# A change to a kernel

A Trainium2 kernel in Tile. Each change is traced through the code before it is run; then its result is given, and at the end why.

## The inputs

From the reference program:

~~~python
D_MODEL = 1024
BATCH = 1
SEQ = 256
DEPTH = 2
CONV_CH = D_MODEL // 2
CONV_WIDTH = 31
SB_HEADS = 8
SB_HEAD_DIM = 64
SB_WIDTH = SB_HEADS * SB_HEAD_DIM
Q_BLOCK = 128
EV_IN = 2 * CONV_CH + 3 * SB_WIDTH
EV_OUT_IN = CONV_CH + SB_WIDTH
LRU_WIDTH = D_MODEL
LRU_BLOCKS = 8
LRU_BLOCK_SIZE = LRU_WIDTH // LRU_BLOCKS
LRU_CONV_WIDTH = 4
LRU_C = 8.0
N_GROUPS = 4
EXPERTS_PER_GROUP = 4
N_EXPERTS = N_GROUPS * EXPERTS_PER_GROUP
TOP_K = 2
GROUP_SCORE_K = 2
D_FF_EXPERT = 512
MOE_BLOCK = 128
N_EVEN = (DEPTH + 1) // 2
N_ODD = DEPTH // 2
EPS = 1e-6
HEAD_DIM = 64
D_ATTN = 512
N_ATTN_HEADS = D_ATTN // HEAD_DIM
D_SGU = 512
N_SGU_GROUPS = 4
SGU_GROUP_DIM = D_SGU // N_SGU_GROUPS
CHUNK = 128
D_MIX = D_ATTN + D_SGU
D_IN = 3 * D_ATTN + 2 * D_SGU
D_FF = 2816
DILATED_PATTERNS = ((128, 1), (512, 4), (2048, 16))
ROPE_THETA = 500000.0
ROPE_DIM = HEAD_DIM // 4
NEG_INF = -1e30
_first_inputs = second_inputs
_narrow_inputs = second_inputs
_drawn_inputs = setup_inputs
def setup_inputs(seed=0):
    out = dict(first_inputs(seed))
    for name, value in second_inputs(seed + 1).items():
        if name != "x":
            out[name + "_2"] = value
    return out
def setup_inputs(seed=0):
    import zlib
    import numpy as np
    out = dict(_drawn_inputs(seed))
    spreads = {}
    factors = {'od_rg_b': 8.0, 'od_ig_b': 3.741}
    for name, (base, spread) in spreads.items():
        noise = np.random.default_rng([zlib.crc32(name.encode()), seed]).standard_normal(out[name].shape)
        drawn = base * np.exp(spread * noise) if base else spread * noise
        out[name] = __import__('jax').numpy.asarray(drawn.astype(out[name].dtype))
    for name, factor in factors.items():
        out[name] = (out[name] * factor).astype(out[name].dtype)
    return out
~~~

## The kernel

This version passes the check below. Parts that the changes do not touch are left out, as marked.

~~~python
import math
from contextlib import ExitStack
import numpy as np
import concourse.bass as bass
import concourse.tile as tile
from concourse import mybir
from concourse._compat import with_exitstack
import concourse._compat as _compat
def _quiet(msg, *args, **kwargs):
    pass
_compat.warn_once_per_call_stack = _quiet
_compat.log.warn_once_per_call_stack = _quiet
try:
    import concourse.bass as _b
    _b.log.warn_once_per_call_stack = _quiet
except Exception:
    pass
F32 = mybir.dt.float32
F32R = mybir.dt.float32r
I32 = mybir.dt.int32
AF = mybir.ActivationFunctionType
OP = mybir.AluOpType
AX = mybir.AxisListType
PSUM = bass.MemoryType.PSUM
P = 128
T = 256
D = 1024
KD = D // P
EPS = 1e-6
NEG = -1e30
DFF = 2816
KF = DFF // P
NRAW = 9
# ... lines 34 to 67 stand in the diff
        ("ln_b", _fm(i["ev_ln_b"][0])),
        ("q_g", np.concatenate([i["ev_q_g"][0]] * 2)[:, None]),
        ("k_g", np.concatenate([i["ev_k_g"][0]] * 2)[:, None]),
        ("cv_w", np.ascontiguousarray(i["od_conv_w"][0].T.reshape(8, P, 4).transpose(1, 0, 2)).reshape(P, 32)),
        ("cv_b", _fm(i["od_conv_b"][0])),
# ... lines 73 to 79 stand in the diff
    ]
_VEC_W = [("c", 8), ("mix_g", 16), ("ffn_g", 16), ("nf1", 16), ("nmx", 16), ("nf2", 16), ("mod_b", 96),
          ("dw_w", 124), ("dw_b", 4), ("ln_g", 4), ("ln_b", 4), ("q_g", 1), ("k_g", 1), ("cv_w", 32),
          ("cv_b", 8), ("rg_b", 8), ("ig_b", 8), ("lam", 8), ("rt_w", 128), ("sgu_b", 8), ("na", 8), ("ns", 8)]
_VOFF = {}
_o = 0
for _n, _w in _VEC_W:
    _VOFF[_n] = (_o, _w)
    _o += _w
VECN = _o
def _constants():
    r = np.arange(P)
    t = np.arange(T)
    parts = []
    def add(name, a):
        parts.append((name, np.ascontiguousarray(a.reshape(P, -1), dtype=np.float32)))
    add("ident", np.eye(P))
    add("sum4", (r[:, None] % 32 == np.arange(16)[None, :]))
    add("ones_d", np.full((P, P), 1.0 / 512))
    add("head_d", (r[:, None] // 64 == r[None, :] // 64) / 64.0)
    add("ntri", -(r[:, None] >= r[None, :]).astype(np.float32))
    add("nones", -np.ones((P, P)))
    add("ones", np.ones((P, P)))
    add("before", (r[:, None] < r[None, :]).astype(np.float32))
    add("slot", np.broadcast_to(r + 1, (P, P)))
# ... lines 105 to 128 left out
def kernel_body(ctx: ExitStack, tc: tile.TileContext, a, out, stop=None, dbg=None):
    nc = tc.nc
    V, S, G, TE = nc.vector, nc.scalar, nc.gpsimd, nc.tensor
    def pool(name, bufs=1, **kw):
        return tc.tile_pool(name=name, bufs=bufs, **kw)
    def phase(name, bufs=1):
        return tc.tile_pool(name=name, bufs=bufs, reuse_waits="tile")
    cp = ctx.enter_context(pool("const"))
    raws = [(ctx.enter_context(pool("raw", NRAW)), NRAW)]
    parts_ = [(ctx.enter_context(pool("hl", NHL)), NHL)]
    turns = {}
# ... lines 140 to 147 left out
    psT = ctx.enter_context(pool("psT", 2, space=PSUM))
    bank, open_banks = {}, ctx.enter_context(ExitStack())
# ... lines 150 to 155 left out
    banks(acc=6)
# ... lines 157 to 169 left out
        nc.sync.dma_start(rbias, bass.AP(tensor=a["router_b"].tensor, offset=a["router_b"].offset,
                                         ap=[[0, P], [1, 16]]))
# ... lines 172 to 174 left out
    def cc(name):
        o, w = _COFF[name]
        return cst[:, o:o + w]
    ident = cc("ident")
# ... lines 179 to 183 left out
    V.memset(epst, EPS)
    def shaped(t_, shape):
        n = int(np.prod(shape[1:]))
        v = t_[:, :n]
        if len(shape) == 3:
            v = v.rearrange("p (a b) -> p a b", b=shape[2])
        elif len(shape) == 4:
            v = v.rearrange("p (a b c) -> p a b c", b=shape[2], c=shape[3])
        return v
    def acc(shape=(P, 512), dt=F32, tag="acc"):
        return shaped(bank[tag].tile([P, 512], dt, name=tag, tag=tag), shape)
    def tpb(shape=(P, 512), dt=F32):
        return shaped(psT.tile([P, 512], dt, name="tp", tag="tp"), shape)
    def tok(t):
        return slice(t * P, (t + 1) * P)
    def half(h):
        return slice(h * 512, (h + 1) * 512)
    def load(ap):
# ... lines 202 to 207 stand in the diff
        with after(begin):
            S.activation(H, src, AF.Copy)
        with after(then):
            eng.tensor_tensor(L, src, H.bitcast(F32), op=OP.subtract)
    turn_of = [0]
    def loadw(ap, pool_every=0, lead=(), begin=None, then=None):
        w = load(ap)
        n, b = ap.shape[1] // 2, ap.shape[2]
        parts = []
        for i in range(2):
            H, L = [shaped(v, (P, n, b)) for v in turn_in(parts_, ("wH", "wL"))]
            turn_of[0] += 1
            split(H, L, w[:, n * i:n * i + n, :],
                  G if i in lead or pool_every and not turn_of[0] % pool_every else V, begin, then)
            parts += [(H[:, j, :], L[:, j, :]) for j in range(n)]
        return parts
    def mm3(o, aH, aL, bH, bL, start, stop):
        TE.matmul(o, aH, bH, start=start, stop=False)
        TE.matmul(o, aH, bL, start=False, stop=False)
        return TE.matmul(o, aL, bH, start=False, stop=stop)
    def kp(w):
        return w.rearrange("(k p) n -> p k n", p=P)
    def small(shape, name, dt=F32, bufs=None):
        return sm.tile([P] + list(shape), dt, name=name, tag=name, bufs=bufs)
    def rstd_of(r, ss, n):
        ms = small([1], "ms")
        V.tensor_scalar(ms, ss, 1.0 / n, EPS, op0=OP.mult, op1=OP.add)
        G.tensor_tensor(r, ms, mhalf, op=OP.pow)
# ... lines 236 to 239 left out
    cond = cp.tile([P, KD], F32, name="cond")
    S.activation(cond, vv("c"), AF.Silu)
    condb = cp.tile([P, KD, 32], F32, name="condb")
    V.tensor_copy(condb, cond.unsqueeze(2).to_broadcast([P, KD, 32]))
    early = {}
    def mod_load(layer, c, hf):
        return load(kp(a["mod_w"][layer])[:, 4 * hf:4 * hf + 4, c * 512:(c + 1) * 512])
    def mod_chunk(layer, c, begin=None):
        ps = acc()
        for hf in range(2):
            raw = early.pop((layer, c, hf), None)
            if raw is None:
                raw = mod_load(layer, c, hf)
            with after(begin):
                for j in range(4):
                    TE.matmul(ps[32 * j:32 * j + 32, :], condb[:, 4 * hf + j, :], raw[:, j, :],
                              start=hf == 0, stop=hf == 1)
        return ps
    def mod_cols(layer, part, h, col, begin=None):
        m4 = small([512], "t512")
# ... lines 260 to 266 stand in the diff
        m4 = small([512], "t512")
        j = 4 * layer + 2 * (part // 3) + h
        sel = cc("sum4")[:, j:j + 1].to_broadcast([P, P])
        pr = acc()
        S.activation(m4, mod_chunk(layer, 2 * part + h, begin), AF.Copy)
        with after(begin):
            TE.matmul(pr, sel, mrow, start=True, stop=False)
        TE.matmul(pr, sel, m4, start=False, stop=True)
        S.activation(row[:, half(h)], pr, AF.Copy)
    def gain_col(A, g, sc, h):
        hs = slice(4 * h, 4 * h + 4)
        V.scalar_tensor_tensor(A[:, hs], sc[:, hs], 1.0, g[:, hs], op0=OP.add, op1=OP.mult)
    class Next:
        def __init__(self, pl=None, gain=None, routed=False):
            self.ss, self.r = small([2, 2], "ss4"), small([2], "rs", bufs=6)
            self.gain, self.routed = gain, routed
            self.H = self.L = self.f = None
            if pl is not None:
                self.H = pl.tile([P, KD, T], F32R, name="xTH", bufs=1)
                self.L = pl.tile([P, KD, T], F32R, name="xTL", bufs=1)
        def route(self, pl, features_pool):
            self.pl = features_pool
            self.f = features_pool.tile([P, KD, T], F32, name="xT", bufs=1)
            self.xH = pl.tile([P, 2, D], F32R, name="xH", bufs=1)
            self.xL = pl.tile([P, 2, D], F32R, name="xL", bufs=1)
        def take(self, t, h):
            xt = x[:, t, half(h)]
# ... lines 294 to 300 stand in the diff
                    V.tensor_copy(self.f[:, 4 * h:4 * h + 4, tok(t)], ps)
            elif self.H is not None:
                features(xt, t, 4 * h, self.gain[:, 4 * h:4 * h + 4], self.H, self.L)
            junk = small([512], "t512")
            if t == 0 or self.H is not None or not (self.routed or h):
                S.activation(junk, xt, AF.Square, accum_out=self.ss[:, t, h:h + 1])
            else:
                V.scalar_tensor_tensor(junk, xt, 1.0, xt, op0=OP.mult, op1=OP.mult,
                                       accum_out=self.ss[:, t, h:h + 1])
            if h:
                s = small([1], "ss")
                V.tensor_add(s, self.ss[:, t, 0:1], self.ss[:, t, 1:2])
                rstd_of(self.r[:, t:t + 1], s, D)
                for hh in range(2 if self.routed else 0):
                    xn = self.pl.tile([P, 512], F32, name="xn", bufs=2)
                    S.activation(xn, x[:, t, half(hh)], AF.Copy, scale=self.r[:, t:t + 1])
                    split(self.xH[:, t, half(hh)], self.xL[:, t, half(hh)], xn, G)
    def normed(pl, r):
        xn = pl.tile([P, 2, D], F32, name="xn")
        for h in range(2):
            V.tensor_scalar(xn[:, 0, half(h)], x[:, 0, half(h)], r[:, 0:1], None, op0=OP.mult)
            S.activation(xn[:, 1, half(h)], x[:, 1, half(h)], AF.Copy, scale=r[:, 1:2])
        return xn
    def transposed(pl, xn, A):
        f = pl.tile([P, KD, T], F32, name="f")
        for k2 in range(4):
# ... lines 327 to 340 left out
    def features(src, t, k0, gain, H, L, begin=None):
        ps = tpb((P, 4, P))
# ... lines 343 to 350 left out
    def add_rows(ps, t, h, row):
        tmp = small([512], "t512")
# ... lines 353 to 356 left out
    def out_proj(w, H, L, order, add, take, first=()):
        ps = [[acc() for h in range(2)] for t in range(2)]
        n = len(order)
        def part(i, kk, t, w):
# ... lines 361 to 364 left out
        held = []
        for i, k2 in enumerate(order):
            ws = first[i] if i < len(first) else out_unit(w, k2)
# ... lines 368 to 387 left out
    def proj_f(wi, col, hH, hL, lead=((), ()), then=None, ps=None, halves=(0, 1)):
        ps = ps or [acc((P, 2, T)) for _ in range(2)]
        for hf in halves:
            ws = unit(wi, col, hf, lead=lead[hf])
# ... lines 392 to 404 left out
    def proj_t(wi, col, n, hH, hL, lead=0, between=None):
        ps = [acc((P, n)) for _ in range(2)]
        step = 2048 // n
        for u in range(KD // step):
            ws = unit(wi, col, u, lead=(0, 1) if u < lead else ()) if n == 512 else loadw(wi[:, step * u:step * (u + 1), col:col + n])
# ... lines 410 to 423 left out
    def input_features(H, L, nx, A, B, late=((), ()), between=None):
# ... lines 425 to 439 left out
    def even_mixer(nx, A, B, late, fill, nxt, ready):
        wi = kp(a["ev_in_w"][0])
        A_VAL, A_GATE, Q, K_, V_ = 0, 512, 1024, 1536, 2048
        with phase("evf") as pf, ExitStack() as inner:
# ... lines 444 to 466 left out
                gate = pp.tile([P, 4, T], F32, name="gate")
# ... lines 468 to 497 left out
            with phase("eva") as pa:
# ... lines 499 to 563 left out
                for c in range(4):
                    V.tensor_mul(cv[:, c, :], cv[:, c, :], rs)
                    last = S.activation(sq[:, c, :], cv[:, c, :], AF.Silu, bias=vv("ln_b")[:, c:c + 1],
# ... lines 567 to 577 left out
        S.activation(y_, y_, AF.Exp, scale=-1.0)
        V.tensor_scalar(s_, y_, 2.0, None, op0=OP.add)
# ... lines 580 to 587 left out
        V.scalar_tensor_tensor(pol, lam, 0.0, pol, op0=OP.min, op1=OP.add)
        V.tensor_scalar(nc8, pol, -8.0, None, op0=OP.mult)
        V.tensor_scalar(pol, pol, 8.0, None, op0=OP.mult)
        return pol, nc8
    def odd_mixer(nx, A, B, fill, nxt, ready):
        wi = kp(a["od_in_w"][0])
        c8, nc8 = lru_decay()
        with phase("odf") as pf, ExitStack() as inner:
# ... lines 596 to 628 left out
            for c in range(KD):
                p_ = acc((P, T))
                TE.matmul(p_, rgw[:, c, :], xc[:, c, :], start=True, stop=True)
                S.activation(r[:, c, :], p_, AF.Sigmoid, bias=vv("rg_b")[:, c:c + 1])
                p_ = acc((P, T))
# ... lines 634 to 640 left out
            for c in range(0, KD, 2):
# ... lines 642 to 645 left out
                last = S.activation(th[:, cs, :], th[:, cs, :], AF.Sqrt)
# ... lines 647 to 651 left out
            first = [out_unit(a["od_out_w"][0], k2) for k2 in (0, 1)[:AHEAD[1]]]
# ... lines 653 to 659 left out
            out_proj(a["od_out_w"][0], featH, featL, (0, 1, 2, 3),
                     lambda ps, t, h: add_rows(ps, t, h, g1), nxt.take, first)
    class Router:
        def __init__(self, pl, layer, A2, B2):
            self.A2, self.B2 = A2, B2
            self.w = pl.tile([P, KD, 32], F32, name="rtA")
            self.b = pl.tile([P, 16], F32, name="rtB")
            self.t = pl.tile([P, 16, KD], F32, name="rtT")
            self.sc2, self.layer = col[layer, 4], layer
        def prepare(self):
            for h in range(2):
                gain_col(self.A2, vv("ffn_g")[:, 8 * self.layer:8 * self.layer + 8], self.sc2, h)
            rt = vv("rt_w").rearrange("p (k e) -> p k e", e=16)
            G.memset(self.w[:, :, 16:], 0.0)
            V.tensor_mul(self.w[:, :, :16], rt, self.A2.unsqueeze(2).to_broadcast([P, KD, 16]))
            ps = tpb((P, 16))
            V.tensor_mul(self.t, rt.rearrange("p k e -> p e k"), self.B2.unsqueeze(1).to_broadcast([P, 16, KD]))
            V.tensor_reduce(self.b, self.t, axis=AX.X, op=OP.add)
            TE.matmul(ps, cc("ones"), self.b, start=True, stop=True)
            V.tensor_copy(self.b, ps)
    def moe(layer, nx, rt, g2, fill, logits_in):
        w1, w3, w2 = a["ex_w1"][layer], a["ex_w3"][layer], a["ex_w2"][layer]
        A2, B2, xH, xL = rt.A2, rt.B2, nx.xH, nx.xL
# ... lines 683 to 692 stand in the diff
                bj_ = b.unsqueeze(2).to_broadcast([P, n, 4, 4])
                gt, ge = [s_[:, :16 * n].rearrange("p (n i j) -> p n i j", i=4, j=4) for s_ in scratch]
                rk = m((n, 4), f"rk{n}")
                V.tensor_tensor(gt, bj_, bi_, op=OP.is_gt)
                V.tensor_tensor(ge, bj_, bi_, op=OP.is_equal)
                V.tensor_mul(ge, ge, tie.unsqueeze(1).to_broadcast([P, n, 4, 4]))
                V.tensor_add(gt, gt, ge)
                V.tensor_reduce(rk, gt, axis=AX.X, op=OP.add)
                return rk
            lg = acc((P, 2, 16))
            for t in range(2):
                ps = acc((P, P))
                for k in range(KD):
                    TE.matmul(ps[32 * (k % 4):32 * (k % 4) + 32, :], rt.w[:, k, :], nx.f[:, k, tok(t)],
# ... lines 707 to 719 stand in the diff
            hi, lo, top = m((8, 2), "hi"), m((8, 2), "lo"), m((3, 8), "top")
            V.tensor_tensor(hi, b2[:, :, :, 0], b2[:, :, :, 1], op=OP.max)
            V.tensor_tensor(lo, b2[:, :, :, 0], b2[:, :, :, 1], op=OP.min)
            V.tensor_tensor(top[:, 0, :], hi[:, :, 0], hi[:, :, 1], op=OP.max)
            V.tensor_tensor(top[:, 1, :], hi[:, :, 0], hi[:, :, 1], op=OP.min)
# ... lines 725 to 780 stand in the diff
                    for kk in range(2):
# ... lines 782 to 789 stand in the diff
                    if between and not k2:
# ... lines 791 to 847 stand in the diff
            def combine(yH, yL, ohT):
                for t in range(2):
                    for h in range(2):
                        ps = acc()
# ... lines 852 to 937 stand in the diff
            tL = pf.tile([P, KF, T], F32R, name="tL", bufs=1)
            pend = []
            def flush():
                for hm, t, c0, n in pend:
                    ps = tpb((P, n // P, P))
                    for j in range(n // P):
                        TE.transpose(ps[:, j, :], hm[:, j * P:(j + 1) * P], ident)
                    ks = slice(c0 // P, (c0 + n) // P)
                    split(tH[:, ks, tok(t)], tL[:, ks, tok(t)], ps)
                pend.clear()
            for c0 in range(0, DFF, 512):
                n = min(512, DFF - c0)
                gate = proj_t(kp(wg), c0, n, nx.H, nx.L, 0 if c0 else lead)
                up = proj_t(kp(wu), c0, n, nx.H, nx.L)
                flush()
                r = nx.r
                for t in range(2):
                    hm = pf.tile([P, 512], F32, name="hm", bufs=3)[:, :n]
                    S.activation(hm, gate[t], AF.Silu, scale=r[:, t:t + 1])
                    V.scalar_tensor_tensor(hm, up[t], r[:, t:t + 1], hm, op0=OP.mult, op1=OP.mult)
                    pend.append((hm, t, c0, n))
            flush()
            def add(ps, t, h):
                V.scalar_tensor_tensor(x[:, t, half(h)], ps, 0.5, x[:, t, half(h)], op0=OP.mult, op1=OP.add)
            out_proj(wd, tH, tL, tuple(range(KF // 2)), add, nxt.take)
    def mixer2(l, nx, nxt):
        wi = kp(a["w_in_2"][l])
        Q, K_, V_, U, G_ = 0, 512, 1024, 1536, 2048
        MIX_AT = 512
        with phase("mx") as pm:
# ... lines 968 to 979 left out
            def emit(o, t, k0, gain, begin=None):
                sq = small([512], "t512")
                ss = small([1], "ss1")
# ... lines 983 to 986 left out
            def scores(t, h4):
                ps = [acc((P, 2, T)) for _ in range(2)]
                for i in range(2):
                    for s in range(2):
                        rows = slice(64 * s, 64 * s + 64)
# ... lines 992 to 995 left out
                for s in range(2):
                    for i in range(2):
                        for part in range(2):
                            last = TE.matmul(ps[s][:, i, :], identr, lnc[part][:, t, :], start=False,
                                             stop=i == 1 and part == 1)
                return (*ps, last)
            with phase("mxq", 2) as pq:
                gated = []
                pg = proj_t(wi, G_, 512, nx.H, nx.L)
# ... lines 1005 to 1031 left out
                for col, H, L, scale in ((Q, qH, qL, 0.125), (K_, kH, kL, 1.0)):
# ... lines 1033 to 1045 left out
                    for t in range(2):
                        pt = tpb((P, 4, P))
# ... lines 1048 to 1063 left out
                def weigh(t, h4, ps, out, sums):
                    for s in range(2):
                        mx = small([2], "mx")
                        V.tensor_reduce(mx, ps[s], axis=AX.X, op=OP.max, negate=True)
                        w = pa.tile([P, 2, T], F32, name="w")
                        hd = [4 * h4 + 2 * i + s for i in range(2)]
                        for i in range(2):
                            S.activation(w[:, i, :], ps[s][:, i, :], AF.Exp, bias=mx[:, i:i + 1],
                                         accum_out=sums[:, hd[i]:hd[i] + 1])
                        pt = tpb((P, 2, 2, P))
                        for i in range(2):
                            for c in range(2):
                                TE.transpose(pt[:, i, c, :], w[:, i, tok(c)], ident)
                        wT = pa.tile([P, 2, 2, P], F32, name="wT")
                        S.activation(wT, pt, AF.Copy)
                        for i in range(2):
                            hs = slice(64 * hd[i], 64 * hd[i] + 64)
                            for c in range(2):
                                TE.matmul(out[:, hs], wT[:, i, c, :], v[:, c, hs], start=c == 0, stop=c == 1)
# ... lines 1083 to 1108 left out
        g2 = rp.tile([P, D], F32, name="g2")
# ... lines 1110 to 1112 left out
        for hf in range(2):
# ... lines 1114 to 1212 left out
~~~

## The check

Each version is built for the chip and then run in the instruction-level simulator with its race detector on. The run must end, and the outputs must be finite and agree with the reference within bounds. A version can fail by a data race, a semaphore race, a deadlock, NaN or inf, wrong values, a read of memory that it has not written, or a refusal by the build. The simulator fills memory that was never written with NaN and refuses most reads of bytes that still belong to an earlier tile. Tile gives a tile its slot at its first write; tiles of one tag take their slots in the order in which the code first writes them, while other ready work may be reordered; a deadlock over slots is found when the kernel is built. The race detector takes semaphore waits and drains, with what follows from them, as order. Queue order serves between TensorE's matmuls and transposes, except in the row-tile case below; on another engine it does not order a compute instruction's write after an earlier compute instruction's read, whatever the distance. It also counts as data races, when nothing orders them, two engines on one PSUM bank and 32-partition quadrant, reads included; two matmuls from different row tiles of one tiling mode into one bank and quadrant; and two Pool instructions in which different Q7 cores both read or both write the same 16 partitions, the cores being counted from each operand's start partition. A wait on an engine's compute instruction covers its earlier compute instructions. Most reads of SBUF or PSUM bytes last written under another tensor's name are refused, padding included.

## Change 1, to the kernel above

~~~diff
--- before.py
+++ after.py
@@ -34,34 +34,36 @@
 RX = 1
 NHL = 4
 NPOOL = 1
-PAIR_AT = 2
 LEAD = ((0, 1), (0,), (0, 1), ())
 FLEAD = 2
 CAT = 2
-W1L = (0,)
 CB = 12
 CS = 3
 AHEAD = (1, 2)
 NEXT = 4
 MFILL = ((2, 0), (2, 0))
 THEN = (512, None)
-POOL_EVERY = 6
 FILL1 = (0, 1, 1)
 FILLS = (0, 0, 2, 2, 1, 1, 2, 2)
 _VEC = {}
 def _fm(v):
     v = np.asarray(v)
     return np.ascontiguousarray(v.reshape(-1, P).T)
+def _fq(v):
+    return np.ascontiguousarray(np.asarray(v).reshape(2, P, 4).transpose(1, 0, 2).reshape(P, 8))
+def _mod_b(b):
+    return np.concatenate([(_fq if part in (3, 4) else _fm)(b[l].reshape(6, D)[part])
+                           for l in range(2) for part in range(6)], 1)
 def _vec_parts(i):
     two = lambda n: np.concatenate([_fm(i[n][0]), _fm(i[n][1])], 1)
     return [
         ("c", _fm(i["c"][0])),
         ("mix_g", two("mix_norm_g")),
-        ("ffn_g", two("ffn_norm_g")),
+        ("ffn_g", np.concatenate([_fq(i["ffn_norm_g"][l]) for l in range(2)], 1)),
         ("nf1", two("norm_ffn1_2")),
         ("nmx", two("norm_mix_2")),
         ("nf2", two("norm_ffn2_2")),
-        ("mod_b", two("mod_b")),
+        ("mod_b", _mod_b(np.asarray(i["mod_b"]))),
         ("dw_w", np.ascontiguousarray(i["ev_dw_w"][0].T.reshape(4, P, 31).transpose(1, 0, 2)).reshape(P, 124)),
         ("dw_b", _fm(i["ev_dw_b"][0])),
         ("ln_g", _fm(i["ev_ln_g"][0])),
@@ -73,7 +75,7 @@
         ("rg_b", _fm(i["od_rg_b"][0])),
         ("ig_b", _fm(i["od_ig_b"][0])),
         ("lam", _fm(i["od_lam"][0])),
-        ("rt_w", np.ascontiguousarray(i["router_w"].reshape(KD, P, 16).transpose(1, 0, 2)).reshape(P, 128)),
+        ("rt_w", np.ascontiguousarray(i["router_w"].reshape(2, P, 4, 16).transpose(1, 0, 2, 3)).reshape(P, 128)),
         ("sgu_b", np.ascontiguousarray(i["sgu_b_2"].transpose(2, 0, 1)).reshape(P, 8)),
         ("na", two("out_norm_attn_2")),
         ("ns", two("out_norm_sgu_2")),
@@ -202,6 +204,18 @@
         v = shaped(*turn_in(raws, ("raw",)), ap.shape)
         nc.sync.dma_start(v, ap)
         return v
+    def chunks(ap):
+        n, nr = ap.shape[1], sum(k for _, k in raws)
+        i = turns["all"] = turns.get("all", -1) + 1
+        if i % (nr + NHL) < nr:
+            v = load(ap)
+            return [v[:, j, :] for j in range(n)]
+        out_ = []
+        for tag in ("wH", "wL"):
+            v = shaped(parts_[0][0].tile([P, 1024], F32, name="raw" + tag, tag=tag, bufs=NHL), (P, n // 2, ap.shape[2]))
+            nc.sync.dma_start(v, ap[:, len(out_):len(out_) + n // 2, :])
+            out_ += [v[:, j, :] for j in range(n // 2)]
+        return out_
     def after(ins):
         return tc.issue_after(ins.ins) if ins else ExitStack()
     def split(H, L, src, eng=V, begin=None, then=None):
@@ -260,7 +274,8 @@
         S.activation(m4, mod_chunk(layer, 2 * part + h, begin), AF.Copy)
         pc = tpb((P, 4))
         for j in range(4):
-            TE.matmul(pc[:, j:j + 1], m4[:, j * P:(j + 1) * P], cc("sum4")[:, 0:1], start=True, stop=True)
+            rows = m4[:, j::4] if part in (3, 4) else m4[:, j * P:(j + 1) * P]
+            TE.matmul(pc[:, j:j + 1], rows, cc("sum4")[:, 0:1], start=True, stop=True)
         o = layer * 48 + part * 8 + 4 * h
         V.tensor_add(col[:, 4 * h:4 * h + 4], pc, vv("mod_b")[:, o:o + 4])
     def mod_rows(layer, part, h, row, begin=None):
@@ -294,7 +309,7 @@
             if self.routed:
                 ps = tpb((P, 4, P))
                 for j in range(4):
-                    TE.transpose(ps[:, j, :], xt[:, j * P:(j + 1) * P], ident)
+                    TE.transpose(ps[:, j, :], xt[:, j::4], ident)
                 if h:
                     S.activation(self.f[:, 4 * h:4 * h + 4, tok(t)], ps, AF.Copy)
                 else:
@@ -683,10 +698,10 @@
         with phase("moe") as pm, ExitStack() as pxs:
             m = lambda shape, name, dt=F32: pm.tile([P] + list(shape), dt, name=name)
             sc, bs, gs = m((2, 16), "sc"), m((2, 16), "bs"), m((2, 4), "gs")
-            gates, den, pos = m((8, 4), "gates"), m((2,), "den"), m((2, 4), "pos")
-            cnt, flag, flagi = m((4,), "cnt"), m((2,), "flag"), m((2,), "flagi", I32)
-            posO, gateO = m((2,), "posO"), m((2, 4), "gateO")
+            gates, den, pos = m((8, 4), "gates"), m((2,), "den"), m((2, 16), "pos")
+            cnt, flag, flagi = m((16,), "cnt"), m((1,), "flag"), m((1,), "flagi", I32)
             tie = cc("tie").rearrange("p (i j) -> p i j", j=4)
+            slot = cc("slot")
             scratch = [m((P,), f"p4{t}") for t in range(2)]
             def rank(b, n):
                 bi_ = b.unsqueeze(3).to_broadcast([P, n, 4, 4])
@@ -707,13 +722,13 @@
                               start=k < 4, stop=k >= 4)
                 p4 = scratch[t]
                 V.tensor_copy(p4, ps)
-                summed = TE.matmul(lg[:, t, :], p4, cc("sum4"), start=True, stop=True)
+                TE.matmul(lg[:, t, :], p4, cc("sum4"), start=True, stop=True)
             r = nx.r
             fills = filler(fill)
             fills(MFILL[layer][0])
             for t in range(2):
                 V.scalar_tensor_tensor(sc[:, t, :], lg[:, t, :], r[:, t:t + 1], rt.b, op0=OP.mult, op1=OP.add)
-            scored = S.activation(sc, sc, AF.Sigmoid)
+            S.activation(sc, sc, AF.Sigmoid)
             V.tensor_add(bs, sc, rbias.unsqueeze(1).to_broadcast([P, 2, 16]))
             b8 = bs.rearrange("p t (g e) -> p (t g) e", e=4)
             b2 = bs.rearrange("p t (g i e) -> p (t g) i e", i=2, e=2)
@@ -725,56 +740,43 @@
             V.tensor_tensor(top[:, 2, :], lo[:, :, 0], lo[:, :, 1], op=OP.max)
             V.tensor_tensor(top[:, 1, :], top[:, 1, :], top[:, 2, :], op=OP.max)
             V.tensor_add(gs.rearrange("p t g -> p (t g)"), top[:, 0, :], top[:, 1, :])
-            gp = m((2, 12), "gp")
-            G.memset(gp, 0.0)
-            gflat, gall = gp[:, 0, 0:8], gp[:, 1, 8:12]
-            gsel = gflat.rearrange("p (t g) -> p t g", t=2)
-            V.tensor_scalar(gsel, rank(gs, 2), 0.0, None, op0=OP.is_equal)
-            V.tensor_copy(gp[:, 1, 4:8], gsel[:, 0, :])
-            V.tensor_add(gall, gsel[:, 0, :], gsel[:, 1, :])
+            sel = m((2, 48), "sel")
+            G.memset(sel, 0.0)
+            gsel = m((8,), "gsel")
+            V.tensor_scalar(gsel, rank(gs, 2).rearrange("p t g -> p (t g)"), 0.0, None, op0=OP.is_equal)
+            chosen = sel[:, 0, 0:32].rearrange("p (n e) -> p n e", e=4)
+            V.scalar_tensor_tensor(chosen, rank(b8, 8), 2.0, gsel.unsqueeze(2).to_broadcast([P, 8, 4]),
+                                   op0=OP.is_lt, op1=OP.mult)
+            V.tensor_copy(sel[:, 1, 16:32], sel[:, 0, 0:16])
+            V.tensor_add(sel[:, 1, 32:48], sel[:, 0, 0:16], sel[:, 0, 16:32])
             fills(MFILL[layer][1])
-            pp = tpb((P, 12))
-            TE.matmul(pp, cc("before"), gp[:, 0, :], start=True, stop=False)
-            TE.matmul(pp, cc("ones"), gp[:, 1, :], start=False, stop=True)
-            V.scalar_tensor_tensor(pos, pp[:, 0:8].rearrange("p (t g) -> p t g", t=2), 1.0, gsel,
+            pp = tpb((P, 48))
+            TE.matmul(pp, cc("before"), sel[:, 0, :], start=True, stop=False)
+            TE.matmul(pp, cc("ones"), sel[:, 1, :], start=False, stop=True)
+            V.scalar_tensor_tensor(pos.rearrange("p t e -> p (t e)"), pp[:, 0:32], 1.0, sel[:, 0, 0:32],
                                    op0=OP.add, op1=OP.mult)
+            V.tensor_copy(cnt, pp[:, 32:48])
             logits_in.close()
             px = pxs.enter_context(phase("moex", 2))
-            def one_hot(*places, tag="oh"):
-                if tag == "oh":
-                    oh = px.tile([P, 2, 2 * P], F32R, name="oh", bufs=1)
-                else:
-                    oh = px.tile([P, 2, 512], F32R, name=tag, bufs=2)
-                for i, place in enumerate(places):
-                    for t in range(2):
-                        V.tensor_scalar(oh[:, t, tok(i)], cc("slot"), place[:, t:t + 1], None, op0=OP.is_equal)
+            def one_hot(q):
+                oh = px.tile([P, 2, 2 * P], F32R, name="oh", bufs=2)
+                for t in range(2):
+                    V.tensor_tensor(oh[:, t, :].rearrange("p (e s) -> p e s", s=64),
+                                    slot[:, :64].unsqueeze(1).to_broadcast([P, 4, 64]),
+                                    pos[:, t, 4 * q:4 * q + 4].unsqueeze(2).to_broadcast([P, 4, 64]), op=OP.is_equal)
                 return oh
-            first = one_hot(pos[:, :, 0], pos[:, :, 1])
-            V.tensor_scalar(cnt, pp[:, 8:12], 128.0, None, op0=OP.is_gt)
-            V.tensor_reduce(flag[:, 0:1], cnt, axis=AX.X, op=OP.add)
-            V.tensor_mul(cnt, cnt, cc("number"))
-            V.tensor_reduce(flag[:, 1:2], cnt, axis=AX.X, op=OP.add)
-            flagged = V.tensor_copy(flagi, flag)
-            es = rank(b8, 8)
-            V.scalar_tensor_tensor(es, es, 2.0, sc.rearrange("p t (g e) -> p (t g) e", e=4), op0=OP.is_lt, op1=OP.mult)
-            V.tensor_mul(gates, es, gflat.unsqueeze(2).to_broadcast([P, 8, 4]))
+            first = one_hot(0)
+            V.tensor_reduce(flag, cnt, axis=AX.X, op=OP.max)
+            V.tensor_scalar(flag, flag, 64.0, None, op0=OP.is_gt)
+            V.tensor_copy(flagi, flag)
             g4t = gates.rearrange("p (t g) e -> p t g e", t=2)
+            V.tensor_mul(gates, chosen, sc.rearrange("p t (g e) -> p (t g) e", e=4))
             V.tensor_reduce(den, g4t, axis=AX.XY, op=OP.add)
             V.reciprocal(den, den)
             V.tensor_mul(g4t, g4t, den.unsqueeze(2).unsqueeze(3).to_broadcast([P, 2, 4, 4]))
-            V.tensor_reduce(posO, pos, axis=AX.X, op=OP.max)
-            V.tensor_scalar(posO, posO, -128.0, None, op0=OP.add)
-            V.tensor_reduce(gateO, gates.rearrange("p (t g) e -> p t e g", t=2), axis=AX.X, op=OP.add)
-            def gather(oh, gates_of, between=None, bank=tpb):
-                n, N = len(gates_of), P * len(gates_of)
-                pg = acc((P, 2, 4))
-                for i, gate in enumerate(gates_of):
-                    for t in range(2):
-                        TE.matmul(pg[:, i, :], oh[:, t, tok(i)].bitcast(F32), gate(t), start=t == 0, stop=t == 1)
-                gg = px.tile([P, 2, 4], F32, name="gg")
-                V.tensor_copy(gg[:, :n, :], pg[:, :n, :])
-                gH = [px.tile([P, KD, P], F32R, name="gH", bufs=3) for _ in range(n)]
-                gL = [px.tile([P, KD, P], F32R, name="gL", bufs=3) for _ in range(n)]
+            gate16 = gates.rearrange("p (t g) e -> p t (g e)", t=2)
+            def gathered(oh, N, between=None, bank=tpb):
+                xg = px.tile([P, KD, 2 * P], F32, name="xg", bufs=2)
                 held = []
                 def rows(k2):
                     ps = bank((P, 2, N))
@@ -782,8 +784,8 @@
                         k = 2 * k2 + kk
                         for t in range(2):
                             for part in (xH, xL):
-                                TE.matmul(ps[:, kk, :], part[:, t, k * P:(k + 1) * P], oh[:, t, :N],
-                                          start=part is xH and t == 0 and kk == 0,
+                                TE.matmul(ps[:, kk, :], part[:, t, 512 * (k // 4) + k % 4:512 * (k // 4) + 512:4],
+                                          oh[:, t, :N], start=part is xH and t == 0 and kk == 0,
                                           stop=part is xL and t == 1 and kk == 1)
                     return ps
                 for k2 in range(4):
@@ -791,57 +793,71 @@
                         held = [rows(0), rows(1)]
                         between()
                     ps = held.pop(0) if held else rows(k2)
-                    fg = shaped(px.tile([P, 512], F32, name="fg", bufs=1), (P, 2, N))
                     for kk in range(2):
                         k = 2 * k2 + kk
-                        if k2 % 2:
-                            S.activation(fg[:, kk, :], ps[:, kk, :], AF.Identity, bias=B2[:, k:k + 1],
+                        if kk:
+                            S.activation(xg[:, k, :N], ps[:, kk, :], AF.Identity, bias=B2[:, k:k + 1],
                                          scale=A2[:, k:k + 1])
                         else:
-                            V.tensor_scalar(fg[:, kk, :], ps[:, kk, :], A2[:, k:k + 1], B2[:, k:k + 1],
+                            V.tensor_scalar(xg[:, k, :N], ps[:, kk, :], A2[:, k:k + 1], B2[:, k:k + 1],
                                             op0=OP.mult, op1=OP.add)
-                    for i in range(n):
-                        split(gH[i][:, 2 * k2:2 * k2 + 2, :], gL[i][:, 2 * k2:2 * k2 + 2, :], fg[:, :, tok(i)])
+                n = N // P
                 pt = bank((P, 2, N), F32R)
                 for t in range(2):
                     for i in range(n):
                         TE.transpose(pt[:, t, tok(i)], oh[:, t, tok(i)], identr)
-                ohT = [px.tile([P, 2, P], F32R, name="ohT", bufs=3) for _ in range(n)]
+                ohT = [px.tile([P, 2, P], F32R, name="ohT", bufs=4) for _ in range(n)]
                 for i in range(n):
                     S.activation(ohT[i], pt[:, :, tok(i)].bitcast(F32), AF.Copy)
-                return [(ohT[i], gg[:, i, :], gH[i], gL[i]) for i in range(n)]
-            def pair(g, between=None):
-                oh = one_hot(pos[:, :, g], pos[:, :, g + 1]) if g else first
-                gat[g], gat[g + 1] = gather(oh, [lambda t, g=g + i: gates[:, 4 * t + g, :] for i in range(2)], between)
-            def up(n, gH, gL, w, early=None):
+                return [(ohT[i], xg[:, :, tok(i)]) for i in range(n)]
+            def four(q, between=None):
+                oh = one_hot(q) if q else first
+                gg = px.tile([P, 2], F32, name="gg", bufs=2)
+                pg = acc((P, 2, 2))
+                for i in range(2):
+                    for t in range(2):
+                        TE.matmul(pg[:, i, :], oh[:, t, tok(i)].bitcast(F32),
+                                  gate16[:, t, 4 * q + 2 * i:4 * q + 2 * i + 2], start=t == 0, stop=t == 1)
+                for s in range(2):
+                    V.tensor_copy(gg[64 * s:64 * s + 64, :], pg[64 * s:64 * s + 64, :, s])
+                for i, (ohT, xg) in enumerate(gathered(oh, 2 * P, between)):
+                    pairs[2 * q + i] = (gg[:, i:i + 1], ohT, xg)
+            def rows4(w, hf):
+                return w.rearrange("(h p j) n -> p h j n", h=2, j=4)[:, hf]
+            def rows2(w, hf):
+                return w.rearrange("(h p j) n -> p h j n", h=2, j=2)[:, hf]
+            def up(two, xg, early=None):
                 ps = acc()
                 for hf in range(2):
-                    ws = early[hf] if early else loadw(kp(w[n])[:, 4 * hf:4 * hf + 4, :], POOL_EVERY)
-                    for kk in range(4):
-                        k = 4 * hf + kk
-                        mm3(ps, gH[:, k, :], gL[:, k, :], *ws[kk], k == 0, k == 7)
+                    ws = early[hf] if early else [chunks(w(hf)) for w in two]
+                    for j in range(4):
+                        k = 4 * hf + j
+                        for s in range(2):
+                            ss = slice(64 * s, 64 * s + 64)
+                            TE.matmul(ps[ss, :], xg[:, k, ss], ws[s][j], start=k == 0, stop=k == 7)
                 return ps
             def turn(hm, bank=tpb):
                 pt = bank((P, 4, P))
                 for k in range(4):
-                    TE.transpose(pt[:, k, :], hm[:, k * P:(k + 1) * P], ident)
-                tH = px.tile([P, 4, P], F32R, name="tH", bufs=1)
-                tL = px.tile([P, 4, P], F32R, name="tL", bufs=1)
-                split(tH, tL, pt)
-                return tH, tL
-            def down(tH, tL, n, y, first, last):
+                    TE.transpose(pt[:, k, :], hm[:, 256 * (k // 2) + k % 2:256 * (k // 2) + 256:2], ident)
+                tf = px.tile([P, 4, P], F32, name="tf", bufs=1)
+                S.activation(tf, pt, AF.Copy)
+                return tf
+            def down(two, tf):
+                y = [acc() for _ in range(2)]
                 for hf in range(2):
-                    ws = loadw(kp(w2[n])[:, 2 * hf:2 * hf + 2, :], POOL_EVERY)
-                    for kk in range(2):
+                    ws = [chunks(w(hf)) for w in two]
+                    for j in range(2):
+                        k = 2 * hf + j
                         for h in range(2):
-                            down_part(tH, tL, ws, 2 * hf + kk, h, y, first, last)
-            def down_part(tH, tL, ws, k, h, y, first, last):
-                H, L = ws[k % 2]
-                mm3(y[h], tH[:, k, :], tL[:, k, :], H[:, half(h)], L[:, half(h)], first and k == 0, last and k == 3)
+                            for s in range(2):
+                                ss = slice(64 * s, 64 * s + 64)
+                                TE.matmul(y[h][ss, :], tf[:, k, ss], ws[s][j][:, half(h)], start=k == 0, stop=k == 3)
+                return y
             def weigh(y):
                 yH, yL = [px.tile([P, 2, 512], F32R, name="yp", bufs=2) for _ in range(2)]
                 for h in range(2):
-                    yg = px.tile([P, 512], F32, name="fg", bufs=1)
+                    yg = px.tile([P, 512], F32, name="yg", bufs=2)
                     V.tensor_mul(yg, y[h], g2[:, half(h)])
                     split(yH[:, h, :], yL[:, h, :], yg)
                 return yH, yL
@@ -852,86 +868,98 @@
                         TE.matmul(ps, ohT[:, t, :], yH[:, h, :], start=True, stop=False)
                         TE.matmul(ps, ohT[:, t, :], yL[:, h, :], start=False, stop=True)
                         V.tensor_add(x[:, t, half(h)], x[:, t, half(h)], ps)
-            def last_down(tH, tL, n, y, ohT):
-                ws = [loadw(kp(w2[n])[:, 2 * hf:2 * hf + 2, :], POOL_EVERY) for hf in range(2)]
-                for h in range(2):
-                    for k in range(4):
-                        down_part(tH, tL, ws[k // 2], k, h, y, False, True)
-                    yg = px.tile([P, 2, 512], F32, name="yp", bufs=2)[:, h, :]
-                    V.tensor_mul(yg, y[h], g2[:, half(h)])
-                    if not h:
-                        first_yg = yg
-                for h, yg in enumerate((first_yg, yg)):
-                    for t in range(2):
-                        ps = acc()
-                        TE.matmul(ps, ohT[:, t, :].bitcast(F32), yg, start=True, stop=True)
-                        V.tensor_add(x[:, t, half(h)], x[:, t, half(h)], ps)
+            def views(n):
+                return [lambda hf, w=w, f=f: f(w[n], hf) for w, f in ((w1, rows4), (w3, rows4), (w2, rows2))]
+            def gated_(h1):
+                hm = px.tile([P, 512], F32, name="hm")
+                S.activation(hm, h1, AF.Silu)
+                return hm
             def overflow():
                 over = nc.values_load(flagi[0:1, 0:1], min_val=0, max_val=1)
-                grp = nc.values_load(flagi[0:1, 1:2], engines=[mybir.EngineType.SP], min_val=0, max_val=3)
                 with tc.If(over > 0):
-                    (ohT, gg, gH, gL), = gather(one_hot(posO, tag="yp"), [lambda t: gateO[:, t, :]], bank=acc)
-                    def rows(w, n, k, c0):
-                        t_ = px.tile([P, 512], F32, name="fg", bufs=1)
-                        nc.sync.dma_start(t_, w[bass.ds(n, 1), k * P:(k + 1) * P, c0:c0 + 512]
-                                          .rearrange("o p n -> p (o n)"))
-                        return t_
-                    def mm2(o, H, L, w, start, stop):
-                        TE.matmul(o, H.bitcast(F32), w, start=start, stop=False)
-                        TE.matmul(o, L.bitcast(F32), w, start=False, stop=stop)
-                    for e in range(4):
-                        n = grp * 4 + e
-                        hm = px.tile([P, 512], F32, name="hm")
-                        for w in (w1, w3):
-                            ps = acc()
-                            for k in range(KD):
-                                mm2(ps, gH[:, k, :], gL[:, k, :], rows(w, n, k, 0), k == 0, k == KD - 1)
-                            if w is w1:
-                                S.activation(hm, ps, AF.Silu)
-                            else:
-                                V.scalar_tensor_tensor(hm, ps, gg[:, e:e + 1], hm, op0=OP.mult, op1=OP.mult)
-                        tH, tL = turn(hm, acc)
-                        for h in range(2):
-                            y = acc()
-                            for k in range(4):
-                                mm2(y, tH[:, k, :], tL[:, k, :], rows(w2, n, k, 512 * h), k == 0, k == 3)
-                            yg = px.tile([P, 512], F32, name="fg", bufs=1)
-                            V.tensor_mul(yg, y, g2[:, half(h)])
-                            for t in range(2):
-                                ps = acc()
-                                TE.matmul(ps, ohT[:, t, :].bitcast(F32), yg, start=True, stop=True)
-                                V.tensor_add(x[:, t, half(h)], x[:, t, half(h)], ps)
-            pend, gat, y, done = None, {}, None, []
-            def finish(p_, tHL):
-                g, e, y = p_
-                down(*tHL, 4 * g + e, y, e == 0, e == 3)
-                if e == 3:
-                    done.append((*weigh(y), gat.pop(g)[0]))
-            first_w = [loadw(kp(w1[0])[:, 0:4, :], lead=(0, 1)),
-                       loadw(kp(w1[0])[:, 4:8, :], lead=W1L, begin=scored)]
-            pair(0, overflow)
+                    f = lambda shape, name, dt=F32: px.tile([P] + list(shape), dt, name=name, bufs=1)
+                    nb, inc, xi = f((16,), "nb"), f((16,), "inc"), f((2, 16), "xi")
+                    ids, idsi = f((9, 16), "ids"), f((9,), "idsi", I32)
+                    x12, g12, tmp = f((2, 2), "x12"), f((2, 2), "g12"), f((2, 16), "xt")
+                    V.tensor_scalar(nb, cnt, 64.0, None, op0=OP.is_gt)
+                    for n_ in (128.0, 192.0):
+                        V.scalar_tensor_tensor(nb, cnt, n_, nb, op0=OP.is_gt, op1=OP.add)
+                    V.tensor_copy(inc[:, 0:1], nb[:, 0:1])
+                    for e in range(1, 16):
+                        V.tensor_add(inc[:, e:e + 1], inc[:, e - 1:e], nb[:, e:e + 1])
+                    V.tensor_tensor(ids[:, :8, :], inc.unsqueeze(1).to_broadcast([P, 8, 16]),
+                                    slot[:, :8].unsqueeze(2).to_broadcast([P, 8, 16]), op=OP.is_lt)
+                    V.tensor_reduce(ids[:, 8, :8], ids[:, :8, :], axis=AX.X, op=OP.add)
+                    V.tensor_scalar(ids[:, 8, :8], ids[:, 8, :8], 15.0, None, op0=OP.min)
+                    V.tensor_copy(ids[:, 8, 8:9], inc[:, 15:16])
+                    V.tensor_copy(idsi, ids[:, 8, 0:9])
+                    V.tensor_sub(inc, inc, nb)
+                    V.tensor_scalar(inc, inc, 64.0, -64.0, op0=OP.mult, op1=OP.add)
+                    V.tensor_add(xi, pos, inc.unsqueeze(1).to_broadcast([P, 2, 16]))
+                    V.tensor_scalar(tmp, pos, 64.0, None, op0=OP.is_gt)
+                    V.tensor_mul(xi, xi, tmp)
+                    V.tensor_reduce(x12[:, 0, :], xi, axis=AX.X, op=OP.max)
+                    V.tensor_reduce(x12[:, 1, :], xi, axis=AX.X, op=OP.add)
+                    V.tensor_sub(x12[:, 1, :], x12[:, 1, :], x12[:, 0, :])
+                    for i in range(2):
+                        V.tensor_tensor(tmp, xi, x12[:, i, :].unsqueeze(2).to_broadcast([P, 2, 16]), op=OP.is_equal)
+                        V.tensor_mul(tmp, tmp, gate16)
+                        V.tensor_reduce(g12[:, i, :], tmp, axis=AX.X, op=OP.add)
+                    blocks = nc.values_load(idsi[0:1, 8:9], min_val=0, max_val=7)
+                    def two_blocks(i):
+                        if i:
+                            V.tensor_scalar(x12, x12, -128.0, None, op0=OP.add)
+                        oh = px.tile([P, 2, 2 * P], F32R, name="oh", bufs=2)
+                        pg = acc((P, 1))
+                        for t in range(2):
+                            o1 = px.tile([P, 2, P], F32, name="o1", bufs=1)
+                            for n_ in range(2):
+                                V.tensor_scalar(o1[:, n_, :], slot, x12[:, n_, t:t + 1], None, op0=OP.is_equal)
+                            V.tensor_add(oh[:, t, :P], o1[:, 0, :], o1[:, 1, :])
+                            for n_ in range(2):
+                                TE.matmul(pg, o1[:, n_, :], g12[:, n_, t:t + 1], start=t == 0 and n_ == 0,
+                                          stop=t == 1 and n_ == 1)
+                        gg = px.tile([P, 2], F32, name="gg", bufs=2)
+                        V.tensor_copy(gg[:, 0:1], pg)
+                        (ohT, xg), = gathered(oh, P, bank=acc)
+                        n2 = [nc.values_load(idsi[0:1, 2 * i + s:2 * i + s + 1], engines=[mybir.EngineType.SP],
+                                             min_val=0, max_val=15) for s in range(2)]
+                        def dyn(w, j):
+                            return [lambda hf, n_=n_: w[bass.ds(n_, 1), (512 if j == 4 else 256) * hf:
+                                                        (512 if j == 4 else 256) * (hf + 1), :]
+                                    .rearrange("o (p j) n -> p (o j) n", j=j) for n_ in n2]
+                        hm = gated_(up(dyn(w1, 4), xg))
+                        V.scalar_tensor_tensor(hm, up(dyn(w3, 4), xg), gg[:, 0:1], hm, op0=OP.mult, op1=OP.mult)
+                        combine(*weigh(down(dyn(w2, 2), turn(hm, acc))), ohT)
+                        if i < 3:
+                            with tc.If(blocks > 2 * (i + 1)):
+                                two_blocks(i + 1)
+                    two_blocks(0)
+            pend, pairs, done = None, {}, []
+            def finish(p_, tf):
+                n, ohT = p_
+                done.append((*weigh(down([views(2 * n + s)[2] for s in range(2)], tf)), ohT))
+            first_w = [[chunks(views(s)[0](hf)) for s in range(2)] for hf in range(2)]
+            four(0, overflow)
             fills()
-            for g in range(4):
-                _, gg, gH, gL = gat[g]
-                for e in range(4):
-                    n = 4 * g + e
-                    h1 = up(n, gH, gL, w1, first_w if n == 0 else None)
-                    if done:
-                        combine(*done.pop())
-                    hm_ = px.tile([P, 512], F32, name="hm")
-                    S.activation(hm_, h1, AF.Silu)
-                    tHL = turn(hm) if pend is not None else None
-                    h3 = up(n, gH, gL, w3)
-                    hm = hm_
-                    V.scalar_tensor_tensor(hm, h3, gg[:, e:e + 1], hm, op0=OP.mult, op1=OP.mult)
-                    if e == PAIR_AT and g == 1:
-                        pair(2)
-                    if pend is not None:
-                        finish(pend, tHL)
-                    if e == 0:
-                        y = [acc() for _ in range(2)]
-                    pend = (g, e, y)
-            last_down(*turn(hm), 15, y, gat[3][0])
+            for n in range(8):
+                gg, ohT, xg = pairs.pop(n)
+                v2 = [views(2 * n + s) for s in range(2)]
+                h1 = up([v[0] for v in v2], xg, None if n else first_w)
+                if done:
+                    combine(*done.pop())
+                hm_ = gated_(h1)
+                tf = turn(hm) if pend is not None else None
+                h3 = up([v[1] for v in v2], xg)
+                hm = hm_
+                V.scalar_tensor_tensor(hm, h3, gg, hm, op0=OP.mult, op1=OP.mult)
+                if n % 2 and n < 7:
+                    four(n // 2 + 1)
+                if pend is not None:
+                    finish(pend, tf)
+                pend = (n, ohT)
+            finish(pend, turn(hm))
+            combine(*done.pop())
     def ffn(nx, wg, wu, wd, nxt, lead=0):
         with phase("ffn", 2) as pf:
             tH = pf.tile([P, KF, T], F32R, name="tH", bufs=1)
~~~

### Trace

1. The hunks, in order.
 - Constants: `PAIR_AT`, `W1L` and `POOL_EVERY` go. `_fq` is added, and `ffn_g` plus parts 3 and 4 of `mod_b` take its layout.
 - `rt_w` takes the same feature order.
 - `chunks` loads raw fp32 weights into tag `raw` or into tags `wH`/`wL`.
 - `mod_cols` and `take` read with a column step of 4.
 - Routing: `sel`, `pos`, `cnt` become per expert.
 - Experts: `gathered`, `four`, `up`, `down`, `turn` handle two experts of 64 slots per 128-row tile. `gH`/`gL` give way to `xg`.
 - Overflow: up to eight extra 64-slot blocks, with nested `tc.If`.
 - Main loop: 8 pairs in place of 16 experts.

2. Does the feature order agree everywhere? `_fq` puts v[512h+4p+j] at column 4h+j. `xt[:, j::4]` in half h gives feature 512h+4p+j on partition p. `m4[:, j::4]` gives the same order for the part-3 and part-4 columns, and `_mod_b` matches. `rt_w` reshaped to (2,P,4,16) has k = 4h+j. The gather takes `512 * (k // 4) + k % 4:...+512:4`; for k=0, 3, 7 that starts at 0, 3, 515 and counts 128 each. `rows4` reads row 512h+4p+j. All agree. The gate rows use `mod_rows` and stay in natural order.

3. The second layer of each expert. `rows2` reads row 256h+2p+j of w2. `turn` takes `256 * (k // 2) + k % 2 : +256 : 2`: k=0 gives 0,2,..; k=3 gives 257,259,... With k = 2*hf+j both name the same rows.

4. Routing. `chosen` = (rank<2)*gsel fills `sel[:,0,0:32]`. Plane 1 gets token block 0 in columns 16:32 and the sum in 32:48. `G.memset(sel, 0.0)` covers plane 0 columns 32:48 and plane 1 columns 0:16, so the 48-wide matmuls read no unwritten bytes. Columns 32:48 sum "ones" over both blocks: the count, equal on all partitions. `pos` is 1-based and 0 where unselected, and `slot` runs from 1, so unselected tokens match no slot.

5. PSUM groups in `up`: `ps[ss, :]` with ss 0:64 and 64:128, K=128, M=64. Does the second `start` clear the first's bits? The Trainium skill's PSUM page limits the clearing to the bank by the 32-partition quadrants written: 0 and 1 for s=0, 2 and 3 for s=1. They are disjoint, and these are column tiles, not row tiles. The same holds for `y[h][ss, :]`. In `pg[:, i, :]` group i=0 ends before i=1 starts, so clearing bits loses nothing. In `gathered`, the single start at kk=0 and part xH clears the bank, and kk=1's first write finds clear bits and overwrites.

6. Two engines on one bank: in `gathered`, V reads `ps[:, 0, :]` and S reads `ps[:, 1, :]`. Is that a collision? Both halves are one tile, and Tile serialises two engines on the same bank within a tensor. It costs time only.

7. Operand legality. `gg[64*s:...]` copies PSUM partitions 64..127 to the same SBUF partitions. The matmul pairs include xH (F32R) with oh (F32R); xg (F32) with raw (F32); `oh.bitcast(F32)` with `gate16` (F32). The `wH` slots are now allocated as F32 tiles of [P,1024] and filled by DMA from F32, so there is no cast on the sync queue. w1 gives 2*512 and w2 1*1024 per half chunk, both 1024. GpSimd touches no PSUM here.

8. Slots in the moex pool.
 - `oh` (2): `first` is held across `overflow` until its transposes; overflow uses the other.
 - `xg` (2): in `four(0)` its first write comes after `between()`, so overflow's tiles come first and are released. At n=1, `four(1)` writes while q=0's is on its last read.
 - `ohT` (4): at n=1, the tiles of n=0 and n=1 plus two new ones make 4. At n=5 the tiles of 4 and 5 plus two again.
 - `gg` (2): q=0's is written before overflow, whose own takes the other.
 - `hm` (2): `hm_` is written while the previous `hm` waits for `turn`.
 - `yp` (2): yH and yL are consumed by `combine` before the next `weigh`.

9. Do `first_w` and overflow deadlock over raw slots? `first_w` takes i=0..3 of the 14-step turn, four of the ten raw slots, and is read only after the `If`. Overflow then draws up to 48 chunks. The turn wraps, but within a pool slots come from the free pool, not a fixed index; at least five raw slots and four wH/wL pairs remain, and each trip holds two chunks at a time. Layer 0 draws 48+96 = 144, so layer 1 starts at 144 mod 14 = 4, with the same picture. How many `early` raws are still held then lies in left-out lines.

10. PSUM during overflow. `held` keeps both `tp` banks, and overflow uses only `acc`: `bank=acc` in `gathered` and `turn(hm, acc)`. It needs at most `y` (2) plus one live at once, against 6. Outside, h1 and h3 are evacuated before `four` and `finish`.

11. Overflow arithmetic. Extra blocks k need 64k+1 tokens per expert out of 512 assignments, so eight would need at least 513; the limit of 7 is right. `ids` counts experts with inc < b for b=1..8, capped at 15. `xi` = pos+64*excl-64, so pos 65 lands at 64*excl+1. A token has at most two such places: max, and sum minus max. Could `g12` for a zero place do harm? It sums unrelated gates, but `o1` compares 0 (or -128 and below) with slots ≥ 1, so the row is zero. `ids[:, 8, 0:9]` is written fully before `idsi` copies it. In `dyn`, "(p j)" with 512*hf or 256*hf gives the orders of steps 2 and 3. Trips i=0..3 cover ids 0..7.

12. Space in moex per partition, old: oh 2048, yp 8192, gH and gL 24576, fg 2048, ohT 3072, hm 4096, tH and tL 4096 = 48128. New: oh 4096, xg 16384, ohT 4096, tf 2048, hm 4096, yp 8192, yg 4096, o1 1024 = 44032, plus about 1.2 KiB of small overflow tiles. It shrinks by more than the 0.4 KiB or so gained in the moe pool.

13. Removed names: `scored`, `summed` and `down_part` lose their printed uses too. `POOL_EVERY` has no printed use left; the bodies of `unit` and `out_unit` are left out.

14. Weighing. No printed access is unordered, unwritten or oversubscribed. The riskiest new access is overflow's chunk loads while `first_w` still holds raw slots; it closes by the raw slots outside `first_w` and the two-chunk need of `ws = [chunks(w(hf)) for w in two]`. The remaining doubt is the nested `If` blocks and unseen uses of removed names. The forecast is a pass.

Verdict before the run: it passes the check (chance of passing: 74 in 100).

### Result

The version deadlocked.

~~~text
DeadlockException: Deadlock detected!
Tile oh_1959 (needed by I-1898, BassTileConditionalBlock from kernel.py::879) is waiting for a slot of tag 'oh' (without tag= or offset=, a tile's tag is its name) of pool 'moex' (bufs=2); only 1 of that tag's slots is held (by oh_1839), but this control-flow block can't start until as many are free as its body uses.
Tile tp_2785 (needed by I-2786, InstMatmult from kernel.py::787) is waiting for a slot of tag 'tp' (without tag= or offset=, a tile's tag is its name) of pool 'psT' (bufs=2); all of that tag's slots are held by tp_1866, tp_1875.
If the tiles on a line above must be live at the same time, raise bufs= for their tag or give some of them another tag.
  line 1237, in kernel: with tile.TileContext(nc) as tc:
~~~

## Trying a fix

Line one: I-1898, overflow's outer `tc.If`, cannot start. oh_1839, built by `one_hot(0)`, holds one of two `oh` slots; its transposes follow `between()`. The unrolled body creates four `oh` tiles and evidently reserves two slots, although they are not live together. Line two follows: `held` keeps tp_1866 and tp_1875, so tp_2785 waits. Step 8's "uses the other" is therefore wrong. The same slip holds for `gg`: q=0's tile is held and four more are made. It likely holds for `raw`: `first_w` holds four of ten while the body draws 48 chunks. The change's switch to nested trips and `chunks` set this off. A repair must give the body slots that nothing outside holds: own tags for `oh` and `gg`, and rows through the idle `yp` instead of `chunks`.

~~~diff
--- before.py
+++ after.py
@@ -827,13 +827,19 @@
             def rows2(w, hf):
                 return w.rearrange("(h p j) n -> p h j n", h=2, j=2)[:, hf]
-            def up(two, xg, early=None):
+            def row(w, j):
+                if isinstance(w, list):
+                    return w[j]
+                v = shaped(px.tile([P, 1024], F32, name="yp", bufs=2), (P, 1, w.shape[2]))
+                nc.sync.dma_start(v, w[:, j:j + 1, :])
+                return v[:, 0, :]
+            def up(two, xg, early=None, get=chunks):
                 ps = acc()
                 for hf in range(2):
-                    ws = early[hf] if early else [chunks(w(hf)) for w in two]
+                    ws = early[hf] if early else [get(w(hf)) for w in two]
                     for j in range(4):
                         k = 4 * hf + j
                         for s in range(2):
                             ss = slice(64 * s, 64 * s + 64)
-                            TE.matmul(ps[ss, :], xg[:, k, ss], ws[s][j], start=k == 0, stop=k == 7)
+                            TE.matmul(ps[ss, :], xg[:, k, ss], row(ws[s], j), start=k == 0, stop=k == 7)
                 return ps
             def turn(hm, bank=tpb):
@@ -844,8 +850,8 @@
                 S.activation(tf, pt, AF.Copy)
                 return tf
-            def down(two, tf):
+            def down(two, tf, get=chunks):
                 y = [acc() for _ in range(2)]
                 for hf in range(2):
-                    ws = [chunks(w(hf)) for w in two]
+                    ws = [get(w(hf)) for w in two]
                     for j in range(2):
                         k = 2 * hf + j
@@ -853,5 +859,5 @@
                             for s in range(2):
                                 ss = slice(64 * s, 64 * s + 64)
-                                TE.matmul(y[h][ss, :], tf[:, k, ss], ws[s][j][:, half(h)], start=k == 0, stop=k == 3)
+                                TE.matmul(y[h][ss, :], tf[:, k, ss], row(ws[s], j)[:, half(h)], start=k == 0, stop=k == 3)
                 return y
             def weigh(y):
@@ -910,5 +916,5 @@
                         if i:
                             V.tensor_scalar(x12, x12, -128.0, None, op0=OP.add)
-                        oh = px.tile([P, 2, 2 * P], F32R, name="oh", bufs=2)
+                        oh = px.tile([P, 2, P], F32R, name="oo", bufs=1)
                         pg = acc((P, 1))
                         for t in range(2):
@@ -920,5 +926,5 @@
                                 TE.matmul(pg, o1[:, n_, :], g12[:, n_, t:t + 1], start=t == 0 and n_ == 0,
                                           stop=t == 1 and n_ == 1)
-                        gg = px.tile([P, 2], F32, name="gg", bufs=2)
+                        gg = px.tile([P, 2], F32, name="go", bufs=1)
                         V.tensor_copy(gg[:, 0:1], pg)
                         (ohT, xg), = gathered(oh, P, bank=acc)
@@ -929,7 +935,7 @@
                                                         (512 if j == 4 else 256) * (hf + 1), :]
                                     .rearrange("o (p j) n -> p (o j) n", j=j) for n_ in n2]
-                        hm = gated_(up(dyn(w1, 4), xg))
-                        V.scalar_tensor_tensor(hm, up(dyn(w3, 4), xg), gg[:, 0:1], hm, op0=OP.mult, op1=OP.mult)
-                        combine(*weigh(down(dyn(w2, 2), turn(hm, acc))), ohT)
+                        hm = gated_(up(dyn(w1, 4), xg, get=lambda w: w))
+                        V.scalar_tensor_tensor(hm, up(dyn(w3, 4), xg, get=lambda w: w), gg[:, 0:1], hm, op0=OP.mult, op1=OP.mult)
+                        combine(*weigh(down(dyn(w2, 2), turn(hm, acc), get=lambda w: w)), ohT)
                         if i < 3:
                             with tc.If(blocks > 2 * (i + 1)):
~~~

The body then asks for no `oh`, `gg`, `raw`, `wH` or `wL` slot. `yp` is first used outside after the block; each row has one reader, so two slots suffice. `oo` and `go` add 1056 bytes per partition to 44032 plus about 1.5 KiB, below the old 48128. New risks are more dynamic DMAs, w2 rows fetched once per half, and the nested blocks' own reservations or registers, which the first message may have hidden. A pass is more likely than not. Chance of passing: 66 in 100.

The patched version gave wrong values.

~~~text
output 0 (1, 256, 1024): relative error 1.692e-01 (under 2e-2 is asked for); farthest at (0, 144, 394): -5.813033103942871 for 8.45007038116455
~~~

### A second try, on top of the first

The first fault is gone: the patched version builds and runs to its end. The wrong values come from a fault the deadlock hid. In the loop over `n`, `finish(pend, tf)` appends pair n-1 to `done`, and the next trip's `combine(*done.pop())` takes it. Trip 7 therefore combines pair 5 and then appends pair 6. After the loop `finish(pend, turn(hm))` appends pair 7, so `done` holds two entries, and the single closing `combine(*done.pop())` takes the newest. Pair 6, experts 12 and 13, never reaches `x`, so tokens sent there miss up to 64 slots of each. The change set this off by replacing `last_down` with this tail; step 8's "consumed by `combine` before the next `weigh`" fails there. This repair combines pair 6 before the last `finish`, whose `weigh` needs both `yp` slots.

~~~diff
--- before.py
+++ after.py
@@ -965,4 +965,5 @@
                     finish(pend, tf)
                 pend = (n, ohT)
+            combine(*done.pop())
             finish(pend, turn(hm))
             combine(*done.pop())
~~~

All eight pairs then reach `x`: six inside trips 2 to 7, and pairs 6 and 7 in the tail. Pair 6's `yp` tiles are read before pair 7's are first written, so two slots still serve; `ohT` holds at most two there, and `combine` needs only free `acc` banks. No tag is added. What could still fail is an error in the overflow trips' dynamic row loads, which the dropped pair could have masked. A pass is likely. Chance of passing: 88 in 100.

The patched version passed the check.

The run confirms the tail repair: the one line added for pair 6 turned wrong values into a pass. The patch cures both faults; the version was not run on a chip. No run tested the `oo`, `go` and `yp` changes apart, nor shows that the overflow trips ran. Overflow gives up its `chunks` loads: rows pass singly through two `yp` slots, and each w2 row is loaded twice per 64-slot block.

## Why change 1 failed

For the deadlock, the message gives the rule: a control-flow block starts only when as many slots of a tag are free as its body uses. The original kernel was protected by `one_hot(posO, tag="yp")`, by a single `gg` in the body, and by expert weights loaded through tag `fg`.

The second rule is that a queue emptied one entry per trip, before that trip appends, needs one pop per entry left after the loop. In the original loop only a group's last expert appended to `done`, and the removed `last_down` added the last group's output to `x` directly, so no entry was left in `done` after the loop.

On a chip. The build stops while the instructions are being ordered, so no program exists and nothing reaches a chip.

The trace in hindsight. Step 8 went wrong: "`first` is held across `overflow` until its transposes; overflow uses the other." It assumed the block claims slots one by one as its body runs, and never counted the body's four nested `oh` tiles against two slots.

The same step passes `gg` with "whose own takes the other". Step 9 relied on "five raw slots and four wH/wL pairs remain" and "each trip holds two chunks". Under the message's rule `gg` and `raw` look like further blockers, though the message names neither and neither was run alone. The patched version keeps the body off both tags.

Step 10 noted that `held` keeps both `tp` banks but did not ask what releases them. The removed `tag="yp"` argument was the printed clue.

Step 8 also took it that "yH and yL are consumed by `combine` before the next `weigh`". No step counted the appends and pops of `done` through the loop's end, where pair 6 stayed behind.

Step 14 repeats step 9's closing, and its "No printed access is unordered, unwritten or oversubscribed" is false for the `oh` slots.

To carry over. When a change adds tiles inside a `tc.If`, count for each tag all the body's tiles, nested blocks included, up to `bufs`, against slots held by tiles first written before the block, not used in it and last read after it. A slot that is enough for one trip may not be enough for the block to start. When a change delays work through a list, count its appends and pops through the last trip and the tail.
